# A change to a kernel

A Trainium2 kernel in Tile. Each change is traced through the code before it is run; then its result is given, and at the end why.

## The inputs

From the reference program:

~~~python
D_MODEL = 2048
BATCH = 1
SEQ = 256
DEPTH = 1
GLA_HEADS = 4
GLA_DK = (D_MODEL // 2) // GLA_HEADS
GLA_DV = D_MODEL // GLA_HEADS
GLA_GATE_RANK = 16
GLA_GATE_NORMALIZER = 16.0
GLA_CHUNK = 64
MLA_HEADS = 16
MLA_Q_RANK = D_MODEL // 4
MLA_KV_RANK = 512
MLA_NOPE = 128
MLA_ROPE = 64
MLA_V = 128
ROPE_THETA = 10000.0
Q_BLOCK = 128
FFN_HIDDEN = ((8 * D_MODEL // 3 + 255) // 256) * 256
NORM_EPS = 1e-6
N_MOD = 6
IN_WIDTHS = (GLA_HEADS * GLA_DK, GLA_HEADS * GLA_DK, GLA_HEADS * GLA_DV, GLA_HEADS * GLA_DV,
             GLA_GATE_RANK, MLA_Q_RANK, MLA_KV_RANK, MLA_ROPE, D_MODEL, D_MODEL)
IN_TOTAL = sum(IN_WIDTHS)
DEPTH_2 = 2
HEAD_DIM = 128
RET_HEADS = 6
RET_W = RET_HEADS * HEAD_DIM
RET_CHUNK = 128
DIFF_HEADS = 4
DIFF_QK = HEAD_DIM // 2
DIFF_W = DIFF_HEADS * HEAD_DIM
LRU_W = 768
LRU_BLOCKS = 8
LRU_BW = LRU_W // LRU_BLOCKS
CONV_W = 4
LRU_C = 8.0
D_MIX = RET_W + DIFF_W + LRU_W
D_IN = sum(SPLIT_SIZES)
EPS = 1e-6
_drawn_inputs = setup_inputs
def setup_inputs(seed=0):
    out = dict(first_inputs(seed))
    for name, value in second_inputs(seed + 1).items():
        if name != "x":
            out[name + "_2"] = value
    return out
def setup_inputs(seed=0):
    import zlib
    import numpy as np
    out = dict(_drawn_inputs(seed))
    spreads = {}
    factors = {'norm_mix_g': 5.543,
     'gla_onorm_g': 8.0,
     'mla_q_norm_g': 8.0,
     'mla_kv_norm_g': 8.0,
     'norm_ffn_g': 4.69,
     'lru_ba_2': 49.81,
     'lru_bx_2': 25.188}
    for name, (base, spread) in spreads.items():
        noise = np.random.default_rng([zlib.crc32(name.encode()), seed]).standard_normal(out[name].shape)
        drawn = base * np.exp(spread * noise) if base else spread * noise
        out[name] = __import__('jax').numpy.asarray(drawn.astype(out[name].dtype))
    for name, factor in factors.items():
        out[name] = (out[name] * factor).astype(out[name].dtype)
    return out
~~~

## The kernel

This version passes the check below. Parts that the changes do not touch are left out, as marked.

~~~python
import math
from contextlib import ExitStack
import numpy as np
import concourse.bass as bass
import concourse.tile as tile
from concourse import mybir
from concourse._compat import with_exitstack
F32 = mybir.dt.float32
F32R = mybir.dt.float32r
I32 = mybir.dt.int32
AF = mybir.ActivationFunctionType
ALU = mybir.AluOpType
AX = mybir.AxisListType
PSUM = bass.MemoryType.PSUM
P = 128
S = 256
D = 2048
KT = D // P
NT = S // P
EPS = 1e-6
FFN = 5632
O_Q, O_K, O_V, O_G, O_LAT, O_GA, O_GB = 0, 1024, 2048, 4096, 6144, 7248, 9296
N_LAT = 1104
L_GK, L_CQ, L_CKV, L_KR = 0, 16, 528, 1040
# ... lines 25 to 30 stand in the diff
    ident = np.eye(P, dtype=f)
    i = np.arange(P)
    cmask = np.where(i[None, :] <= i[:, None], 0.0, -1e30).astype(f)
    tri = ((i[:, None] <= i[None, :]) & (i[:, None] // 64 == i[None, :] // 64)).astype(f) / f(16.0)
    jj, ii = i[:, None], i[None, :]
    masks = [((ii // 128 == jj // 128) & (ii // 64 == 1) & (jj // 64 == 0))]
    for g in LEVELS:
        masks.append((ii // (2 * g) == jj // (2 * g)) & (ii // g % 2 == 1) & (jj // g % 2 == 0))
    masks.append(ii == jj)
# ... lines 40 to 45 left out
    rel = (np.arange(S)[None, :] - i[:, None]).astype(np.float64)
    dec = np.where(rel >= 0, np.exp(np.maximum(rel, 0)[None] * lg[:, None, None]), 0.0) * 128.0 ** -0.5
    dec = np.ascontiguousarray(dec.astype(f).transpose(1, 0, 2))
    return {"c_ident": ident, "c_cmask": cmask, "c_tri": tri, "c_gmask": np.ascontiguousarray(gmask),
            "c_inv": inv, "c_decay": dec}
@with_exitstack
def tile_two_blocks(ctx: ExitStack, tc: tile.TileContext, I: dict, out: bass.AP, stop=None):
    nc = tc.nc
    vec, act, pe = nc.vector, nc.scalar, nc.tensor
    pool = lambda name, bufs=1, **k: tc.tile_pool(name=name, bufs=bufs, **k)
# ... lines 56 to 63 stand in the diff
    px = ctx.enter_context(pool("px", 2, space=PSUM))
    def const(name, shape, src):
        t = cp.tile(shape, F32, name=name)
        nc.sync.dma_start(t, src)
        return t
    ident = const("ident", [P, P], I["c_ident"])
    x_in = I["x"][0]
    X = cp.tile([P, NT, D], F32, name="X")
    cs = ExitStack()
    stp = cs.enter_context(pool("stp"))
    stg = stp.tile([P, P], F32, name="stg")
    rows = lambda ap: ap.rearrange("(r p) -> r p", p=P)
    nc.sync.dma_start(stg[0:16], rows(I["c"][0]))
    nc.sync.dma_start(stg[16:32], rows(I["norm_mix_g"][0]))
    nc.sync.dma_start(stg[32:128], rows(I["ada_b"][0]))
    for t in range(NT):
        nc.sync.dma_start(X[:, t], x_in[t * P:(t + 1) * P, :])
    stg2 = stp.tile([64, P], F32, name="stg2")
    nc.sync.dma_start(stg2[0:16], rows(I["norm_ffn_g"][0]))
    for l in range(2):
        nc.sync.dma_start(stg2[16 + 16 * l:32 + 16 * l], rows(I["pre_norm_g_2"][l]))
    nc.sync.dma_start(stg2[48:52], rows(I["mla_q_norm_g"][0]))
    nc.sync.dma_start(stg2[52:56], rows(I["mla_kv_norm_g"][0]))
    nc.sync.dma_start(stg2[56:58], I["diff_subln_g_2"])
    nc.sync.dma_start(stg2[58:62], rows(I["gla_onorm_g"][0]))
    nc.sync.dma_start(stg2[62:64], I["diff_subln_g_2"])
    cmask = const("cmask", [P, P], I["c_cmask"])
    ones = cp.tile([P, P], F32, name="ones")
    vec.memset(ones, 1.0)
    def ptile(pool_, shape, tag):
        return pool_.tile(shape, F32, tag=tag, name=tag)
    def transpose_cols(src, n, w, name):
        ps = ptile(pt, [P, 4, P], "tp")
        pe.transpose(ps[0:w, 0, 0:n], src, ident[0:n, 0:n])
        t = cp.tile([w, n], F32, name=name)
# ... lines 99 to 102 left out
    cs.close()
    cT = cp.tile([P, KT], F32, name="cT")
    act.activation(cT, vc[:, 0:16], AF.Silu)
    g_mix, ada_bT = vc[:, 16:32], vc[:, 32:128]
    g_ffn = vc2[:, 0:16]
# ... lines 108 to 110 left out
    def rstd(ss, n, count, name):
        v = sm.tile([P, n], F32, tag="rs_v" + str(n), name="rs_v")
        y = sm.tile([P, n], F32, tag=name, name=name)
        w = sm.tile([P, n], F32, tag="rs_w" + str(n), name="rs_w")
        vec.tensor_scalar(v, ss, 1.0 / count, EPS, ALU.mult, ALU.add)
        vec.tensor_scalar(y.bitcast(I32), v.bitcast(I32), -0.5, 1597463007.0, ALU.mult, ALU.add)
        for _ in range(3):
            if n == 1:
                vec.tensor_scalar(w, y, y, v, ALU.mult, ALU.mult)
# ... lines 120 to 122 left out
            vec.tensor_scalar(w, w, -0.5, 0.5, ALU.mult, ALU.add)
            if n == 1:
                vec.scalar_tensor_tensor(y, y, w, y, ALU.mult, ALU.add)
# ... lines 126 to 129 left out
    def sumsq(src, dst):
        n = src.shape[-1]
        junk = ev.tile([P, 512], F32, tag="junk", name="junk", bufs=1)
        act.activation(junk[:, 0:n], src, AF.Square, accum_out=dst)
    def row_rstd(ssc, name):
        s = sm.tile([P, 1], F32, tag="ssum", name="ssum")
        vec.reduce_sum(s, ssc, axis=AX.X)
        return rstd(s, 1, D, name)
    def split(H, L, src):
# ... lines 139 to 157 stand in the diff
            gb = blocks[g0:g0 + group]
            W = [wblock(w, r0, nk, n0, nw) for (_, r0, nk) in gb]
            for t in range(NT):
                sl = slice(t * P, (t + 1) * P)
                for bi, (k0, _, nk) in enumerate(gb):
                    H, L = W[bi]
                    for k in range(nk):
                        first = g0 + bi == 0 and k == 0
                        last = g0 + bi == nb - 1 and k == nk - 1
                        o = ps[t][:, 0:nw]
                        pe.matmul(o, AH[:, k0 + k, sl], L[:, k, 0:nw], start=first, stop=False)
                        pe.matmul(o, AH[:, k0 + k, sl], H[:, k, 0:nw], start=False, stop=False)
# ... lines 170 to 175 stand in the diff
        for q in range(n):
            pe.transpose(ps[:, q], src[:, q * P:(q + 1) * P], ident)
        sl = (slice(None), slice(k0, k0 + n), slice(t * P, (t + 1) * P))
        if gain is None:
            split(AH[sl], AL[sl], ps[:, 0:n])
            return
        tmp = ev.tile([P, 4, P], F32, tag="tT", name="tT", bufs=2)
        for q in range(n):
            if shift is None:
                act.mul(tmp[:, q], ps[:, q], gain[:, q:q + 1])
            else:
                act.activation(tmp[:, q], ps[:, q], AF.Identity, scale=gain[:, q:q + 1], bias=shift[:, q:q + 1])
        split(AH[sl], AL[sl], tmp[:, 0:n])
    def norm_to_T(src, r, A, t, gain, shift=None, width=D):
        for c in range(width // 512):
            xs = ev.tile([P, 512], F32, tag="ev", name="xs")
# ... lines 192 to 236 stand in the diff
        tl = lambda name, dt=F32: tp_.tile([P, NT, P], dt, name=name)
        pos_i = tp_.tile([P, 2, NT], I32, name="pos_i")
        pos_f = tp_.tile([P, 2, NT], F32, name="pos_f")
        nc.sync.dma_start(pos_i[:, 0], I["positions"][0].rearrange("(t p) -> p t", p=P))
        nc.sync.dma_start(pos_i[:, 1], I["positions_2"][0].rearrange("(t p) -> p t", p=P))
        inv = tp_.tile([P, P], F32, name="inv")
        nc.sync.dma_start(inv, I["c_inv"][0].partition_broadcast(P))
        vec.tensor_copy(pos_f, pos_i)
        ang = tl("ang")
        for t in range(NT):
            vec.tensor_scalar(ang[:, t, 0:32], inv[:, 0:32], pos_f[:, 0, t:t + 1], None, ALU.mult)
            vec.tensor_scalar(ang[:, t, 32:128], inv[:, 32:128], pos_f[:, 1, t:t + 1], None, ALU.mult)
        MAGIC = 1.5 * 2.0 ** 23
        TWO_PI = 2.0 * math.pi
        def parts(v, bits):
            res = []
            for b in bits:
                e = math.floor(math.log2(abs(v))) - b + 1
                p_ = float(np.float32(round(v / 2.0 ** e) * 2.0 ** e)) if b < 24 else float(np.float32(v))
                res.append(p_)
# ... lines 257 to 260 left out
        def wrap(v):
            vec.tensor_scalar(tmp, v, 1.0 / TWO_PI, MAGIC, ALU.mult, ALU.add)
            vec.tensor_scalar(tmp, tmp, MAGIC, None, ALU.subtract)
            for p_ in C2PI:
                vec.scalar_tensor_tensor(v, tmp, -p_, v, ALU.mult, ALU.add)
        def rnd(dst, src, q):
            vec.tensor_scalar(dst, src, MAGIC * q, None, ALU.add)
            vec.tensor_scalar(dst, dst, MAGIC * q, None, ALU.subtract)
        def fold(v, q):
# ... lines 270 to 273 left out
            acc = tl("fa%d" % int(math.log2(q)))
            vec.tensor_scalar(kk, kk, 1.0 / q, None, ALU.mult)
            vec.tensor_scalar(acc, kk, ca, None, ALU.mult)
            wrap(acc)
            vec.scalar_tensor_tensor(acc, kk, cb, acc, ALU.mult, ALU.add)
            return acc
# ... lines 280 to 287 left out
        vec.tensor_scalar(tmp, ang, -1.0, None, ALU.mult)
        vec.tensor_tensor(tmp, tmp, ang, ALU.max)
        vec.tensor_scalar(tmp, tmp, -1.0, math.pi / 2, ALU.mult, ALU.add)
        act.activation(trig[:, 0], tmp, AF.Sin)
    def rope(dst, src, t, c0, half, nh, tmp):
        cos = trig[:, 0, t, c0:c0 + half].unsqueeze(1)
        sin = trig[:, 1, t, c0:c0 + half].unsqueeze(1).broadcast_to([P, nh, half])
        s4 = src.rearrange("p (h c f) -> p h c f", c=2, f=half)
        d4 = dst.rearrange("p (h c f) -> p h c f", c=2, f=half)
        t4 = tmp.rearrange("p (h c f) -> p h c f", c=2, f=half)
        for c in range(2):
            vec.tensor_mul(d4[:, :, c], s4[:, :, c], cos.broadcast_to([P, nh, half]))
            vec.tensor_mul(t4[:, :, c], s4[:, :, 1 - c], sin)
# ... lines 301 to 319 stand in the diff
        cqT = (mp.tile([P, 4, S], F32R, name="cqh"), mp.tile([P, 4, S], F32R, name="cql"))
        ckT = (mp.tile([P, 4, S], F32R, name="ckh"), mp.tile([P, 4, S], F32R, name="ckl"))
        krT = mp.tile([P, S], F32, name="krT")
        gkT = cp.tile([17, S], F32, name="gkT")
        vec.memset(gkT, 1.0)
        for t in range(NT):
            for (o0, A, g, nm) in ((L_CQ, cqT, g_lq, "r_cq"), (L_CKV, ckT, g_lkv, "r_ck")):
                ss = sm.tile([P, 1], F32, tag="ss" + nm, name="ss")
                sumsq(lat[:, t, o0:o0 + 512], ss)
                norm_to_T(lat[:, t, o0:o0 + 512], rstd(ss, 1, 512, nm), A, t, g, None, 512)
            kr = ev.tile([P, 512], F32, tag="ev", name="kr")
            rope(kr[:, 0:64], lat[:, t, L_KR:L_KR + 64], t, 0, 32, 1, kr[:, 64:128])
            vec.tensor_copy(kr[:, 64:128], kr[:, 0:64])
            ps = ptile(pt, [P, 4, P], "tp")
            pe.transpose(ps[:, 0], kr[:, 0:128], ident)
            vec.tensor_copy(krT[:, t * P:(t + 1) * P], ps[:, 0])
            ps = ptile(pt, [P, 4, P], "tp")
            pe.transpose(ps[0:16, 0], lat[:, t, 0:16], ident)
            vec.tensor_copy(gkT[0:16, t * P:(t + 1) * P], ps[0:16, 0])
# ... lines 339 to 347 stand in the diff
                qr = ev.tile([P, 256], F32, tag="qr", name="qr", bufs=1)
                act.copy(q[:, 0:384], ps)
                q3 = q[:, 0:384].rearrange("p (h f) -> p h f", h=2)
                s4 = q3[:, :, 128:192].rearrange("p h (c f) -> p h c f", c=2)
                d4 = qr[:, 0:128].rearrange("p (h c f) -> p h c f", h=2, c=2)
                t4 = qr[:, 128:256].rearrange("p (h c f) -> p h c f", h=2, c=2)
# ... lines 354 to 360 left out
                pst = ptile(pt, [P, 4, P], "tp")
                pe.transpose(pst[:, 0], q[:, 0:128], ident)
                pe.transpose(pst[:, 1], q[:, 192:320], ident)
                pe.transpose(pst[:, 2], qr[:, 0:128], ident)
                act.copy(qT[:, :, t * P:(t + 1) * P], pst[:, 0:3])
            def ev_kv(t, ps):
                k = ev.tile([P, 512], F32, tag="ev", name="k")
                p4 = ps.rearrange("p (h c f) -> p h c f", h=2, c=2)
                act.copy(k[:, 0:256].rearrange("p (h f) -> p h f", h=2), p4[:, :, 0])
                act.copy(v[:, t], p4[:, :, 1])
                pst = ptile(pt, [P, 4, P], "tp")
                for hh in range(2):
                    pe.transpose(pst[:, hh], k[:, hh * P:(hh + 1) * P], ident)
                act.copy(kT[:, :, t * P:(t + 1) * P], pst[:, 0:2])
            lin(cqT, wuq, pr * 384, 384, ev_q)
            lin(ckT, wukv, pr * 512, 512, ev_kv)
            return qT, kT, v
        def mla_att(pr, qT, kT, v):
            for hh in range(2):
                ps = ptile(px, [P, 512], "px")
                r64 = slice(hh * 64, hh * 64 + 64)
                segs = ((0, 0, 128), (1, 128, 256))
                for (t, o0, nk) in segs:
                    pe.matmul(ps[:, o0:o0 + nk], qT[:, hh, t * P:(t + 1) * P], kT[:, hh, 0:nk], start=True, stop=False)
                    pe.matmul(ps[:, o0:o0 + nk], qT[r64, 2, t * P:(t + 1) * P], krT[r64, 0:nk], start=False, stop=True)
                dg = ps[:, 0:384].rearrange("p (b f) -> p b f", f=P)[:, 0:3:2]
                vec.tensor_tensor(dg, dg, cmask.unsqueeze(1).broadcast_to([P, 2, P]), ALU.add)
                mx = sm.tile([P, 2], F32, tag="mx", name="mx")
                e = ev.tile([P, 384], F32, tag="e", name="e", bufs=2)
                den = sm.tile([P, 2], F32, tag="den", name="den")
                for (t, o0, nk) in segs:
                    vec.reduce_max(mx[:, t:t + 1], ps[:, o0:o0 + nk], axis=AX.X)
                vec.tensor_scalar(mx, mx, -SC, None, ALU.mult)
                for (t, o0, nk) in segs:
                    act.activation(e[:, o0:o0 + nk], ps[:, o0:o0 + nk], AF.Exp, scale=SC, bias=mx[:, t:t + 1],
                                   accum_out=den[:, t:t + 1])
                vec.reciprocal(den, den)
                for (t, o0, nk) in segs:
                    vec.tensor_scalar(e[:, o0:o0 + nk], e[:, o0:o0 + nk], den[:, t:t + 1], None, ALU.mult)
                pst = ptile(pt, [P, 4, P], "tp")
                for b in range(3):
                    pe.transpose(pst[:, b], e[:, b * P:(b + 1) * P], ident)
                pT = ev.tile([P, 3, P], F32, tag="pT", name="pT", bufs=2)
                vec.tensor_copy(pT, pst[:, 0:3])
                po = ptile(px, [P, 512], "px")
                pe.matmul(po[:, 0:256], v[:, 0, hh], pT[:, 0:2].rearrange("p b f -> p (b f)"), start=True, stop=False)
# ... lines 407 to 412 stand in the diff
            if prev is not None:
                mla_att(pr - 1, *prev)
            prev = cur
# ... lines 416 to 430 stand in the diff
        gp = c2.enter_context(pool("glap"))
        gp2 = c2.enter_context(pool("glap2", 2))
        gmask = gp.tile([P, 8, P], F32, name="gmask")
# ... lines 434 to 442 stand in the diff
            nc.sync.dma_start(gkw[0:16], I["gla_gk_w"][0, :, hc])
            nc.sync.dma_start(gkw[16:17], I["gla_gk_b"][0:1, hc])
            for t in range(NT):
                ps = ptile(px, [P, 512], "px")
                z = ps[:, 0:256]
                pe.matmul(z, gkT[:, t * P:(t + 1) * P], gkw, start=True, stop=True)
                e = ev.tile([P, 384], F32, tag="e", name="ge", bufs=2)[:, 0:256]
                u = ev.tile([P, 512], F32, tag="ev", name="gu")
# ... lines 451 to 453 left out
                vec.tensor_scalar(b, e, 1.0, None, ALU.add)
                act.activation(a, b, AF.Ln)
                vec.scalar_tensor_tensor(b, b, -1.0, e, ALU.add, ALU.subtract)
                vec.tensor_sub(a, b, a)
                vec.scalar_tensor_tensor(la[:, t], z, 0.0, a, ALU.min, ALU.add)
            ps = ptile(px, [P, 512], "px")
            for f in range(2):
                for t in range(NT):
                    pe.matmul(ps[:, f * S + t * P:f * S + (t + 1) * P], la[:, t, f * P:(f + 1) * P], tri,
                              start=True, stop=True)
# ... lines 464 to 471 stand in the diff
                    act.copy(q[:, 0:256], ps)
                    pst = ptile(pt, [P, 4, P], "tp")
                    for f_ in range(2):
                        pe.transpose(pst[:, f_], q[:, f_ * P:(f_ + 1) * P], ident)
                    act.copy(qkT[:, 2 * j:2 * j + 2, t * P:(t + 1) * P], pst[:, 0:2])
                return f
            def ev_v(t, ps):
                act.copy(v[:, t], ps)
            lin(h, w_in, O_Q + hd * 256, 256, ev_qk(0))
            lin(h, w_in, O_K + hd * 256, 256, ev_qk(1))
            lin(h, w_in, O_V + hd * 512, 512, ev_v)
            return qkT, v
        def gla_att(hd, bT, qkT, v):
            att = gp.tile([P, 2, P], F32, tag="att", name="att")
            attx = gp.tile([P, P], F32, tag="attx", name="attx")
            q3, k3 = qkT[:, 0:2], qkT[:, 2:4]
# ... lines 488 to 490 left out
            def fold_level(g):
                d = gp2.tile([P, 2, S], F32, tag="gd", name="gd")
                qk = gp2.tile([P, 2, S], F32, tag="gqk", name="gqk")
                b0, b1 = halves(bT, g)
                d0, d1 = halves(d, g)
                n = b0.shape[1]
                last = b0[:, :, g - 1:g].broadcast_to([P, n, g])
                vec.tensor_sub(d0, last, b0)
# ... lines 499 to 504 left out
                k0, k1 = halves(k3, g)
                o0, o1 = halves(qk, g)
                vec.tensor_mul(o0, k0, d0)
# ... lines 508 to 510 left out
            for m in range(4):
                ps = ptile(px, [P, 512], "px")
                for j in range(2):
# ... lines 514 to 519 left out
                    for t in range(NT):
                        sl = slice(t * P, (t + 1) * P)
# ... lines 522 to 525 left out
                for j in range(2):
# ... lines 527 to 529 left out
                    else:
                        ms = ev.tile([P, 256], F32, tag="qr", name="ms", bufs=1)
# ... lines 532 to 534 left out
            d = gp2.tile([P, 2, S], F32, tag="gd", name="gdx")
            qk = gp2.tile([P, 2, S], F32, tag="gqk", name="gqkx")
            for f in range(2):
# ... lines 538 to 540 left out
                vec.tensor_scalar(d[:, f, 0:64], bT[:, f, 0:64], -1.0, e0, ALU.mult, ALU.add)
                vec.tensor_scalar(d[:, f, 0:64], d[:, f, 0:64], e1, None, ALU.add)
                vec.tensor_scalar(d[:, f, 64:128], bT[:, f, 64:128], -1.0, e1, ALU.mult, ALU.add)
                vec.tensor_copy(d[:, f, 128:192], bT[:, f, 128:192])
                vec.tensor_scalar(d[:, f, 192:256], bT[:, f, 192:256], e2, None, ALU.add)
            act.activation(d, d, AF.Exp)
            vec.tensor_mul(qk[:, :, 0:128], k3[:, :, 0:128], d[:, :, 0:128])
            vec.tensor_mul(qk[:, :, 128:256], q3[:, :, 128:256], d[:, :, 128:256])
            ps = ptile(px, [P, 512], "px")
# ... lines 550 to 556 stand in the diff
                    pe.matmul(ps, attx, v[:, 0], start=True, stop=False)
                pe.matmul(ps, att[:, t], v[:, t], start=t == 0, stop=True)
                ss = sm.tile([P, 1], F32, tag="ssgo%d" % t, name="ss")
                act.copy(o[:, t], ps)
                sumsq(ps, ss)
                r = rstd(ss, 1, 512, "r_go%d" % t)
                vec.tensor_scalar(o[:, t], o[:, t], r, None, ALU.mult)
            return o
        def gla_out(hd, o):
            def ev_g(t, ps):
                s = ev.tile([P, 512], F32, tag="ev", name="gs")
# ... lines 568 to 570 left out
            lin(h, w_in, O_G + hd * 512, 512, ev_g)
        prev = None
        for hd in range(4):
            bT = gla_gate(hd)
            pj = gla_proj(hd)
            o = gla_att(hd, bT, *pj)
            gla_out(hd, o)
    if stop == "gla":
        return
# ... lines 580 to 619 stand in the diff
    if stop == "mix":
# ... lines 621 to 632 stand in the diff
            a = new_T(op, "o")
            for j in range(nch):
                cn = (n0 + j) * 512
                sg = {}
                def ev_g1(t, ps):
                    s = ev.tile([P, 512], F32, tag="ev", name="fs")
                    act.activation(s, ps, AF.Silu)
                    sg[t] = s
                def ev_u1(t, ps, j=j):
                    vec.tensor_mul(sg[t], sg[t], ps)
# ... lines 643 to 650 stand in the diff
            for n in range(4):
                def ev_d(t, ps, n=n):
                    c = slice(n * 512, (n + 1) * 512)
                    s = ev.tile([P, 512], F32, tag="ev", name="dg")
                    vec.tensor_mul(s, ps, gf[:, c])
                    vec.tensor_add(X[:, t, c], X[:, t, c], s)
                    if last:
                        sumsq(X[:, t, c], ssx[t][:, n:n + 1])
                blocks = [(k, (n0 * 4 + k) * P, 4) for k in range(0, nch * 4, 4)]
                lin(a, w2, n * 512, 512, ev_d, blocks)
            n0 += nch
    if stop == "ffn":
        return dump()
    c_blk.close()
    def row_bcast(pool_, name, src):
        r = pool_.tile([P, D], F32, name=name)
        nc.sync.dma_start(r, src.partition_broadcast(P))
        return r
    with ExitStack() as c2:
        rowp = c2.enter_context(pool("rowp3"))
        fg = row_bcast(rowp, "fg", I["final_norm_g"])
        ssn = [sm.tile([P, 4], F32, tag="ssn%d" % t, name="ssn") for t in range(NT)]
        for t in range(NT):
            r = row_rstd(ssx[t], "r_x%d" % t)
            for c in range(4):
                sl = slice(c * 512, (c + 1) * 512)
                vec.scalar_tensor_tensor(X[:, t, sl], X[:, t, sl], r, fg[:, sl], ALU.mult, ALU.mult)
                sumsq(X[:, t, sl], ssn[t][:, c:c + 1])
        ssx = ssn
    if stop == "final":
        return dump()
    for l in range(2):
        h = new_T(hp, "h")
        for t in range(NT):
            norm_to_T(X[:, t], row_rstd(ssx[t], "r_x%d" % t), h, t, g_pre[l])
        wi, wo = I["w_in_2"][l], I["w_out_2"][l]
        lam_init = 0.8 - 0.6 * math.exp(-0.3 * l)
        with ExitStack() as c1:
            kp = c1.enter_context(pool("kp%d" % l))
            y = kp.tile([P, NT, D], F32, name="y")
            hl, ro, do = y[:, :, 0:768], y[:, :, 768:1536], y[:, :, 1536:2048]
            sub_g = kp.tile([P, 1], F32, name="sub_g")
            vec.tensor_scalar(sub_g, vc2[:, 56 + l:57 + l], 1.0 - lam_init, None, ALU.mult)
            with ExitStack() as c2:
                up = c2.enter_context(pool("up%d" % l))
                rp = c2.enter_context(pool("rp%d" % l))
                rp2 = c2.enter_context(pool("rp2%d" % l, 2))
                st = up.tile([64, 96], F32, name="st")
                r96 = lambda ap: ap.rearrange("(r p) -> r p", p=96)
                for j in range(4):
                    nc.sync.dma_start(st[8 * j:8 * j + 8], r96(I["lru_conv_w_2"][l, j]))
                for j, nm in enumerate(("lru_conv_b_2", "lru_ba_2", "lru_bx_2", "lru_lambda_2")):
                    nc.sync.dma_start(st[32 + 8 * j:40 + 8 * j], r96(I[nm][l]))
                ps = ptile(pt, [P, 4, P], "tp")
                pe.transpose(ps[0:96, 0, 0:64], st, ident[0:64, 0:64])
# ... lines 706 to 709 left out
                vec.tensor_scalar(ls[:, 0], lam, -1.0, None, ALU.mult)
                vec.tensor_tensor(ls[:, 0], ls[:, 0], lam, ALU.min)
                act.activation(ls[:, 1], ls[:, 0], AF.Exp)
                vec.tensor_scalar(ls[:, 2], ls[:, 1], 2.0, None, ALU.add)
# ... lines 714 to 716 left out
                vec.tensor_scalar(ls[:, 4], ls[:, 3], 2.0 / 17, 2.0 / 15, ALU.mult, ALU.add)
                for c_ in (13, 11, 9, 7, 5, 3, 1):
                    vec.tensor_mul(ls[:, 4], ls[:, 4], ls[:, 3])
                    vec.tensor_scalar(ls[:, 4], ls[:, 4], 2.0 / c_, None, ALU.add)
# ... lines 721 to 725 left out
                vec.tensor_scalar(lsp, ls[:, 5], 8.0, None, ALU.mult)
                vec.tensor_scalar(lsn, ls[:, 5], -8.0, None, ALU.mult)
                lxs = hl
                def ev_lx(c):
                    def f(t, ps):
                        act.copy(lxs[:, t, c * 384:(c + 1) * 384], ps)
                    return f
                for c in range(2):
                    lin(h, wi, U_X + c * 384, 384, ev_lx(c))
                def lru(bq):
                    xp = up.tile([96, 4, S + 3], F32, tag="xp", name="xp")
                    xc = up.tile([96, 4, S], F32, tag="xc", name="xc")
                    rr = up.tile([96, 4, S], F32, tag="rr", name="rr")
                    ii = up.tile([96, 4, S], F32, tag="ii", name="ii")
                    wa = up.tile([96, 4, 96], F32, tag="wa", name="wa")
                    wx = up.tile([96, 4, 96], F32, tag="wx", name="wx")
                    bs = slice(bq * 4, bq * 4 + 4)
                    nc.sync.dma_start(wa, I["lru_wa_2"][l, bs].rearrange("b k j -> k b j"))
                    nc.sync.dma_start(wx, I["lru_wx_2"][l, bs].rearrange("b k j -> k b j"))
                    vec.memset(xp[:, :, 0:3], 0.0)
                    for t in range(NT):
                        ps = ptile(pt, [P, 4, P], "tp")
                        for b in range(4):
                            c0 = (bq * 4 + b) * 96
                            pe.transpose(ps[0:96, b], lxs[:, t, c0:c0 + 96], ident)
                        act.copy(xp[:, :, 3 + t * P:3 + (t + 1) * P], ps[0:96])
                    for b in range(4):
                        bb = bq * 4 + b
                        col = lambda j: lc[:, 8 * j + bb:8 * j + bb + 1]
                        vec.tensor_scalar(xc[:, b], xp[:, b, 0:S], col(0), col(4), ALU.mult, ALU.add)
                        for j in range(1, 4):
                            vec.scalar_tensor_tensor(xc[:, b], xp[:, b, j:j + S], col(j), xc[:, b], ALU.mult, ALU.add)
                        for (w_, dst, j) in ((wa, rr, 5), (wx, ii, 6)):
                            ps = ptile(px, [P, 512], "px")
                            pe.matmul(ps[0:96, 0:S], w_[:, b], xc[:, b], start=True, stop=True)
                            act.activation(dst[:, b], ps[0:96, 0:S], AF.Sigmoid, bias=col(j))
# ... lines 762 to 766 left out
                    sq = xp[:, :, 0:S]
                    act.activation(sq, rr, AF.Square)
                    vec.scalar_tensor_tensor(xc, sq, 1.0, xc, ALU.add, ALU.mult)
                    act.activation(xc, xc, AF.Sqrt)
                    vec.tensor_mul(ii, ii, xc)
                    for b in range(4):
                        vec.tensor_tensor_scan(xc[:, b], rr[:, b], ii[:, b], 0.0, ALU.mult, ALU.add)
                    for t in range(NT):
                        ps = ptile(pt, [P, 4, P], "tp")
                        for b in range(4):
                            pe.transpose(ps[:, b, 0:96], xc[:, b, t * P:(t + 1) * P], ident[0:96, 0:96])
                        act.copy(hl[:, t, bq * 384:(bq + 1) * 384].rearrange("p (b f) -> p b f", b=4), ps[:, :, 0:96])
                decay = rp.tile([P, 3, S], F32, name="decay")
                def ret(c):
                    qkT = rp.tile([P, 6, S], F32, tag="qkT", name="rqkT")
                    v = rp.tile([P, NT, 384], F32, tag="v", name="rv")
                    def ev_qk(j):
                        def f(t, ps):
                            q = ev.tile([P, 512], F32, tag="ev", name="rq")
                            tm = ev.tile([P, 384], F32, tag="e", name="rt", bufs=2)
                            rope(q[:, 0:384], ps, t, 32, 64, 3, tm)
                            pst = ptile(pt, [P, 4, P], "tp")
                            for hh in range(3):
                                pe.transpose(pst[:, hh], q[:, hh * P:(hh + 1) * P], ident)
                            act.copy(qkT[:, 3 * j:3 * j + 3, t * P:(t + 1) * P], pst[:, 0:3])
# ... lines 792 to 835 left out
                qkT = rp.tile([P, 2, 4, S], F32, tag="qkT", name="dqkT")
                dv = rp.tile([P, NT, 512], F32, tag="v", name="dv")
                def ev_dqk(j):
                    def f(t, ps):
                        q = ev.tile([P, 512], F32, tag="ev", name="dq")
                        tm = ev.tile([P, 512], F32, tag="ev", name="dt")
                        rope(q, ps, t, 96, 32, 8, tm)
                        pst = ptile(pt, [P, 4, P], "tp")
                        for hh in range(4):
                            pe.transpose(pst[:, hh], q[:, hh * P:(hh + 1) * P], ident)
                        act.copy(qkT[:, j, :, t * P:(t + 1) * P], pst)
# ... lines 847 to 853 left out
                for hh in range(4):
                    es = []
                    den = sm.tile([P, 4], F32, tag="dden", name="dden")
                    for cc in range(2):
# ... lines 858 to 863 left out
                        dg = ps[:, 0:384].rearrange("p (b f) -> p b f", f=P)[:, 0:3:2]
# ... lines 865 to 880 left out
                    pst = ptile(pt, [P, 4, P], "tp")
# ... lines 882 to 897 left out
            with ExitStack() as c2:
                rowp = c2.enter_context(pool("rowp4%d" % l))
                mT = new_T(rowp, "o")
                def ev_gate(o, k0, nk, gain=None):
                    def f(t, ps):
                        s = ev.tile([P, 512], F32, tag="ev", name="gt")[:, 0:nk * P]
                        act.activation(s, ps, AF.Silu)
                        vec.tensor_mul(s, s, o[:, t])
                        to_T(s, mT, k0, t, nk, gain)
# ... lines 907 to 912 left out
                blocks = [(k, k * P, 4) for k in (12, 8, 4, 0)]
# ... lines 914 to 921 left out
                ssx = [sm.tile([P, 4], F32, tag="ssc%d" % t, name="ssx") for t in range(NT)]
# ... lines 923 to 954 left out
~~~

## The check

Each version is built for the chip and then run in the instruction-level simulator with its race detector on. The run must end, and the outputs must be finite and agree with the reference within bounds. A version can fail by a data race, a semaphore race, a deadlock, NaN or inf, wrong values, a read of memory that it has not written, or a refusal by the build. The simulator fills memory that was never written with NaN and refuses most reads of bytes that still belong to an earlier tile. Tile gives a tile its slot at its first write; tiles of one tag take their slots in the order in which the code first writes them, while other ready work may be reordered; a deadlock over slots is found when the kernel is built.

## Change 1, to the kernel above

~~~diff
--- before.py
+++ after.py
@@ -25,6 +25,7 @@
 R_Q, R_K, R_V, R_G = 0, 768, 1536, 2304
 D_Q, D_K, D_V, D_G = 3072, 3584, 4096, 4608
 U_X, U_G = 5120, 5888
+BK, RB, WB = 2, 4, 6
 LEVELS = (32, 16, 8, 4, 2, 1)
 def shape_constants():
     f = np.float32
@@ -56,8 +57,8 @@
     outf = out[0]
     cp = ctx.enter_context(pool("cp"))
     sm = ctx.enter_context(pool("sm", 2))
-    rawp = ctx.enter_context(pool("rawp", 2))
-    wp = ctx.enter_context(pool("wp", 4))
+    rawp = ctx.enter_context(pool("rawp", RB))
+    wp = ctx.enter_context(pool("wp", WB))
     ev = ctx.enter_context(pool("ev", 3))
     pm = ctx.enter_context(pool("pm", 4, space=PSUM))
     pt = ctx.enter_context(pool("pt", 2, space=PSUM))
@@ -139,19 +140,22 @@
         act.copy(H, src)
         vec.tensor_sub(L, src, H.bitcast(F32))
     def wload(w, r0, nk, n0, nw):
-        r = rawp.tile([P, 4, 512], F32, tag="raw", name="raw")
+        r = rawp.tile([P, BK, 512], F32, tag="raw", name="raw")
         nc.sync.dma_start(r[:, 0:nk, 0:nw], w[r0:r0 + nk * P, n0:n0 + nw].rearrange("(k p) n -> p k n", p=P))
         return r
     def wblock(w, r0, nk, n0, nw):
         r = wload(w, r0, nk, n0, nw)
-        H = wp.tile([P, 4, 512], F32R, tag="wh", name="wh")
-        L = wp.tile([P, 4, 512], F32R, tag="wl", name="wl")
+        H = wp.tile([P, BK, 512], F32R, tag="wh", name="wh")
+        L = wp.tile([P, BK, 512], F32R, tag="wl", name="wl")
         split(H[:, 0:nk, 0:nw], L[:, 0:nk, 0:nw], r[:, 0:nk, 0:nw])
         return H, L
+    hook = [False]
     def lin(A, w, n0, nw, evac, blocks=None, group=2):
         AH, AL = A
         if blocks is None:
             blocks = [(k, k * P, 4) for k in range(0, AH.shape[1], 4)]
+        blocks = [(k0 + i, r0 + i * P, min(BK, nk - i)) for (k0, r0, nk) in blocks for i in range(0, nk, BK)]
+        group = group * 4 // BK
         ps = [ptile(pm, [P, 512], "pm") for _ in range(NT)]
         nb = len(blocks)
         for g0 in range(0, nb, group):
@@ -170,6 +174,8 @@
                         pe.matmul(o, AL[:, k0 + k, sl], H[:, k, 0:nw], start=False, stop=last)
                 if g0 + group >= nb:
                     evac(t, ps[t][:, 0:nw])
+            if hook[0]:
+                ada_step()
     def to_T(src, A, k0, t, n=4, gain=None, shift=None):
         AH, AL = A
         ps = ptile(pt, [P, 4, P], "tp")
@@ -192,45 +198,43 @@
             vec.tensor_scalar(xs, src[:, c * 512:(c + 1) * 512], r, None, ALU.mult)
             to_T(xs, A, c * 4, t, 4, gain[:, c * 4:c * 4 + 4], None if shift is None else shift[:, c * 4:c * 4 + 4])
     ada_w = I["ada_w"][0]
-    def ada_acc(pool_, n0):
-        acc = pool_.tile([P, 512], F32, tag="acc", name="acc", bufs=2)
-        for kg in range(4):
-            r = wload(ada_w, kg * 512, 4, n0, 512)
-            for k in range(4):
-                col = cT[:, kg * 4 + k:kg * 4 + k + 1]
+    def ada_steps(ci, n):
+        acc = ap.tile([P, 512], F32, tag="acc", name="acc", bufs=2)
+        for kg in range(KT // BK):
+            r = wload(ada_w, kg * BK * P, BK, ci * D + n * 512, 512)
+            for k in range(BK):
+                col = cT[:, kg * BK + k:kg * BK + k + 1]
                 if kg == 0 and k == 0:
                     vec.tensor_scalar(acc, r[:, k], col, None, ALU.mult)
                 else:
                     vec.scalar_tensor_tensor(acc, r[:, k], col, acc, ALU.mult, ALU.add)
-        return acc
-    def ada_cols(pool_, ci, n, dst):
-        acc = ada_acc(pool_, ci * D + n * 512)
+            if kg < KT // BK - 1:
+                yield
         ps = ptile(px, [P, 512], "px")
         for q in range(4):
             pe.matmul(ps[:, q:q + 1], acc[:, q * P:(q + 1) * P], ones[:, 0:1], start=True, stop=True)
-        vec.tensor_add(dst[:, n * 4:n * 4 + 4], ps[:, 0:4], ada_bT[:, ci * 16 + n * 4:ci * 16 + n * 4 + 4])
-    def ada_row(pool_, ci, n, dst):
-        acc = ada_acc(pool_, ci * D + n * 512)
+        c = slice(n * 4, n * 4 + 4)
+        vec.tensor_add(mod[:, ci, c], ps[:, 0:4], ada_bT[:, ci * 16 + n * 4:ci * 16 + n * 4 + 4])
+        g = {1: g_mix, 4: g_ffn}.get(ci)
+        if g is not None:
+            vec.scalar_tensor_tensor(mod[:, ci, c], mod[:, ci, c], 1.0, g[:, c], ALU.add, ALU.mult)
+        yield
+    late = (0 for ci in (2, 4, 3, 5) for n in range(4) for _ in ada_steps(ci, n))
+    def ada_step():
+        next(late, None)
+    def gate_row(ci, n, dst):
+        dg = ev.tile([P, 4, P], F32, tag="tT", name="dg", bufs=2)
+        for q in range(4):
+            vec.tensor_scalar(dg[:, q], ident, mod[:, ci, n * 4 + q:n * 4 + q + 1], None, ALU.mult)
         ps = ptile(px, [P, 512], "px")
-        pe.matmul(ps, ones, acc, start=True, stop=True)
-        vec.tensor_add(dst[:, n * 512:(n + 1) * 512], ps, dst[:, n * 512:(n + 1) * 512])
-    mod = cp.tile([P, 4, KT], F32, name="mod")
-    with ExitStack() as c2:
-        ap = c2.enter_context(pool("ap"))
-        for n in range(4):
-            ada_cols(ap, 1, n, mod[:, 1])
-            ada_cols(ap, 0, n, mod[:, 0])
-    vec.scalar_tensor_tensor(mod[:, 1], mod[:, 1], 1.0, g_mix, ALU.add, ALU.mult)
+        pe.matmul(ps, ones, dg.rearrange("p q n -> p (q n)"), start=True, stop=True)
+        vec.tensor_copy(dst, ps)
+    mod = cp.tile([P, 6, KT], F32, name="mod")
+    ap = ctx.enter_context(pool("ap"))
     hp = ctx.enter_context(pool("hp"))
     def new_T(pool_, name, kt=KT):
         return (pool_.tile([P, kt, S], F32R, tag=name + "h", name=name + "h"),
                 pool_.tile([P, kt, S], F32R, tag=name + "l", name=name + "l"))
-    h = new_T(hp, "h")
-    for t in range(NT):
-        ssc = sm.tile([P, 4], F32, tag="ssc%d" % t, name="ssc")
-        for c in range(4):
-            sumsq(X[:, t, c * 512:(c + 1) * 512], ssc[:, c:c + 1])
-        norm_to_T(X[:, t], row_rstd(ssc, "r_x%d" % t), h, t, mod[:, 1], mod[:, 0])
     trig = cp.tile([P, 2, NT, P], F32, name="trig")
     with ExitStack() as c2:
         tp_ = c2.enter_context(pool("trigp"))
@@ -301,19 +305,55 @@
         vec.tensor_sub(d4[:, :, 0], d4[:, :, 0], t4[:, :, 0])
         vec.tensor_add(d4[:, :, 1], d4[:, :, 1], t4[:, :, 1])
     w_in = I["w_in"][0]
+    dp = ctx.enter_context(pool("dp", space=bass.MemoryType.DRAM))
+    ga_dram = dp.tile([NT, 4, P, 512], F32, name="ga_dram")
     c_blk = ExitStack()
     op = c_blk.enter_context(pool("op"))
-    dp = ctx.enter_context(pool("dp", space=bass.MemoryType.DRAM))
-    m_dram = dp.tile([NT, 4, P, 512], F32, name="m_dram")
+    h = new_T(hp, "h")
+    xT = op.tile([P, KT, S], F32, tag="oh", name="xT")
+    lat = op.tile([P, NT, N_LAT], F32, tag="ol", name="lat")
+    for t in range(NT):
+        ssc = sm.tile([P, 4], F32, tag="ssc%d" % t, name="ssc")
+        for c in range(4):
+            sumsq(X[:, t, c * 512:(c + 1) * 512], ssc[:, c:c + 1])
+        r = row_rstd(ssc, "r_x%d" % t)
+        for c in range(4):
+            xs = ev.tile([P, 512], F32, tag="ev", name="xs")
+            vec.tensor_scalar(xs, X[:, t, c * 512:(c + 1) * 512], r, None, ALU.mult)
+            ps = ptile(pt, [P, 4, P], "tp")
+            for q in range(4):
+                pe.transpose(ps[:, q], xs[:, q * P:(q + 1) * P], ident)
+            act.copy(xT[:, c * 4:c * 4 + 4, t * P:(t + 1) * P], ps)
+    with ExitStack() as c2:
+        gap = c2.enter_context(pool("gap"))
+        gap2 = c2.enter_context(pool("gap2", 2))
+        ga = gap.tile([P, NT, D], F32, name="ga")
+        cols = [(O_LAT + c * 368, 368, lat, c * 368, 0) for c in range(3)]
+        cols += [(O_GB + c * 512, 512, X, c * 512, 1) for c in range(4)]
+        cols += [(O_GA + c * 512, 512, ga, c * 512, 2) for c in range(4)]
+        for g in range(4):
+            for ci in (1, 0):
+                for _ in ada_steps(ci, g):
+                    pass
+            ht = gap2.tile([P, 4, S], F32, tag="ht", name="ht")
+            for k in range(4):
+                kt = g * 4 + k
+                vec.tensor_scalar(ht[:, k], xT[:, kt], mod[:, 1, kt:kt + 1], mod[:, 0, kt:kt + 1], ALU.mult, ALU.add)
+            ks = slice(g * 4, g * 4 + 4)
+            split(h[0][:, ks], h[1][:, ks], ht)
+            for (n0, nw, part, c0, kind) in cols:
+                def ev_part(t, ps):
+                    pa = part[:, t, c0:c0 + nw]
+                    if g == 0:
+                        act.copy(pa, ps)
+                        return
+                    vec.tensor_add(pa, ps, pa)
+                    if g == 3 and kind:
+                        act.activation(pa, pa, AF.Sigmoid)
+                        if kind == 2:
+                            nc.sync.dma_start(ga_dram[t, c0 // 512], pa)
+                lin(h, w_in, n0, nw, ev_part, [(g * 4, g * 512, 4)], 1)
     oT = new_T(op, "o")
-    Xf = X.rearrange("p t d -> p (t d)")
-    lat = Xf[:, 0:NT * N_LAT].rearrange("p (t d) -> p t d", t=NT)
-    def ev_lat(c):
-        def f(t, ps):
-            act.copy(lat[:, t, c * 368:c * 368 + 368], ps)
-        return f
-    for c in range(3):
-        lin(h, w_in, O_LAT + c * 368, 368, ev_lat(c))
     with ExitStack() as c2:
         mp = c2.enter_context(pool("mlap"))
         mp2 = c2.enter_context(pool("mlap2", 2))
@@ -339,9 +379,8 @@
         wuq, wukv = I["mla_wuq"][0], I["mla_wukv"][0]
         SC = 192.0 ** -0.5
         def mla_proj(pr):
-            b0 = (2208, 0)[pr % 2]
-            qT = Xf[:, b0:b0 + 768].rearrange("p (b s) -> p b s", b=3)
-            kT = Xf[:, b0 + 768:b0 + 1280].rearrange("p (b s) -> p b s", b=2)
+            qT = mp2.tile([P, 3, S], F32, tag="qT", name="qT")
+            kT = mp2.tile([P, 2, S], F32, tag="kT", name="kT")
             v = mp2.tile([P, NT, 2, P], F32, tag="v", name="v")
             def ev_q(t, ps):
                 q = ev.tile([P, 512], F32, tag="ev", name="q")
@@ -407,6 +446,7 @@
                 pe.matmul(po[:, 128:256], v[:, 1, hh], pT[:, 2], start=False, stop=True)
                 kt = pr * 2 + hh
                 split(oT[0][:, kt], oT[1][:, kt], po[:, 0:256])
+        hook[0] = True
         prev = None
         for pr in range(8):
             cur = mla_proj(pr)
@@ -416,15 +456,9 @@
         mla_att(7, *prev)
         mla_wo = I["mla_wo"][0]
         for n in range(4):
-            sg = {}
-            def ev_gb(t, ps):
-                s = ev.tile([P, 512], F32, tag="ev", name="sg")
-                act.activation(s, ps, AF.Sigmoid)
-                sg[t] = s
             def ev_mo(t, ps, n=n):
-                vec.tensor_mul(sg[t], ps, sg[t])
-                nc.sync.dma_start(m_dram[t, n], sg[t])
-            lin(h, w_in, O_GB + n * 512, 512, ev_gb)
+                c = slice(n * 512, (n + 1) * 512)
+                vec.tensor_mul(X[:, t, c], ps, X[:, t, c])
             lin(oT, mla_wo, n * 512, 512, ev_mo)
     oT = new_T(op, "o")
     with ExitStack() as c2:
@@ -434,9 +468,8 @@
         nc.sync.dma_start(gmask, I["c_gmask"])
         tri = gp.tile([P, P], F32, name="tri")
         nc.sync.dma_start(tri, I["c_tri"])
-        xv = lambda i, k: Xf[:, i * 1024:(i + 1) * 1024].rearrange("p (k n) -> p k n", k=k)
         def gla_gate(hd):
-            la = Xf[:, 3072:3584].rearrange("p (t n) -> p t n", t=NT)
+            la = gp.tile([P, NT, 256], F32, tag="la", name="la")
             bT = gp2.tile([P, 2, S], F32, tag="bT", name="bT")
             gkw = gp.tile([17, 256], F32, tag="gkw", name="gkw")
             hc = slice(hd * 256, (hd + 1) * 256)
@@ -464,8 +497,8 @@
             vec.tensor_copy(bT, ps.rearrange("p (f s) -> p f s", f=2))
             return bT
         def gla_proj(hd):
-            qkT = xv(0, 4)
-            v = xv(1, NT)
+            qkT = gp.tile([P, 4, S], F32, tag="qkT", name="qkT")
+            v = gp.tile([P, NT, 512], F32, tag="gv", name="gv")
             def ev_qk(j):
                 def f(t, ps):
                     q = ev.tile([P, 512], F32, tag="ev", name="gq")
@@ -550,7 +583,7 @@
             for f in range(2):
                 pe.matmul(ps[:, 0:P], qk[:, f, 0:P], qk[:, f, P:2 * P], start=f == 0, stop=f == 1)
             vec.tensor_scalar(attx, ps[:, 0:P], 1.0 / 16.0, None, ALU.mult)
-            o = xv(2, NT)
+            o = gp.tile([P, NT, 512], F32, tag="go", name="go")
             for t in range(NT):
                 ps = ptile(px, [P, 512], "px")
                 if t == 1:
@@ -580,40 +613,30 @@
     gla_wo, w_out = I["gla_wo"][0], I["w_out"][0]
     with ExitStack() as c2:
         rowp = c2.enter_context(pool("rowp"))
-        gm = rowp.tile([P, D], F32, name="gm")
-        nc.sync.dma_start(gm, I["ada_b"][0, 2 * D:3 * D].partition_broadcast(P))
-        for n in range(4):
-            ada_row(rowp, 2, n, gm)
-        sga = X
-        for n in range(4):
-            def ev_ga(t, ps, n=n):
-                act.activation(sga[:, t, n * 512:(n + 1) * 512], ps, AF.Sigmoid)
-            lin(h, w_in, O_GA + n * 512, 512, ev_ga)
         mT = new_T(hp, "h")
         for n in range(4):
             def ev_go(t, ps, n=n):
                 c = slice(n * 512, (n + 1) * 512)
                 s = ev.tile([P, 512], F32, tag="ev", name="mg")
-                mr = rowp.tile([P, 512], F32, tag="xr", name="mr", bufs=2)
-                nc.sync.dma_start(mr, m_dram[t, n])
-                vec.tensor_mul(s, ps, sga[:, t, c])
-                vec.tensor_add(s, s, mr)
+                gr = rowp.tile([P, 512], F32, tag="xr", name="gr", bufs=2)
+                nc.sync.dma_start(gr, ga_dram[t, n])
+                vec.tensor_mul(s, ps, gr)
+                vec.tensor_add(s, s, X[:, t, c])
                 to_T(s, mT, n * 4, t)
             lin(oT, gla_wo, n * 512, 512, ev_go)
         ssx = [sm.tile([P, 4], F32, tag="ssc%d" % t, name="ssx") for t in range(NT)]
         for n in range(4):
-            def ev_wo(t, ps, n=n):
+            gm = rowp.tile([P, 512], F32, tag="gm", name="gm", bufs=2)
+            gate_row(2, n, gm)
+            def ev_wo(t, ps, n=n, gm=gm):
                 c = slice(n * 512, (n + 1) * 512)
                 xr = rowp.tile([P, 512], F32, tag="xr", name="xr", bufs=2)
                 nc.sync.dma_start(xr, x_in[t * P:(t + 1) * P, c])
                 s = ev.tile([P, 512], F32, tag="ev", name="yg")
-                vec.tensor_mul(s, ps, gm[:, c])
+                vec.tensor_mul(s, ps, gm)
                 vec.tensor_add(X[:, t, c], s, xr)
                 sumsq(X[:, t, c], ssx[t][:, n:n + 1])
             lin(mT, w_out, n * 512, 512, ev_wo)
-            ada_cols(rowp, 4, n, mod[:, 3])
-            ada_cols(rowp, 3, n, mod[:, 2])
-    vec.scalar_tensor_tensor(mod[:, 3], mod[:, 3], 1.0, g_ffn, ALU.add, ALU.mult)
     def dump():
         for t in range(NT):
             nc.sync.dma_start(outf[t * P:(t + 1) * P, :], X[:, t])
@@ -621,12 +644,11 @@
         return dump()
     h = new_T(hp, "h")
     for t in range(NT):
-        norm_to_T(X[:, t], row_rstd(ssx[t], "r_x%d" % t), h, t, mod[:, 3], mod[:, 2])
+        norm_to_T(X[:, t], row_rstd(ssx[t], "r_x%d" % t), h, t, mod[:, 4], mod[:, 3])
     w1, w2 = I["ffn_w_in"][0], I["ffn_w_down"][0]
     with ExitStack() as c2:
         rowp = c2.enter_context(pool("rowp2"))
         gf = rowp.tile([P, D], F32, name="gf")
-        nc.sync.dma_start(gf, I["ada_b"][0, 5 * D:6 * D].partition_broadcast(P))
         n0 = 0
         thirds = (4, 4, 3)
         for ti, nch in enumerate(thirds):
@@ -643,8 +665,9 @@
                     to_T(sg[t], a, j * 4, t)
                 lin(h, w1, cn, 512, ev_g1)
                 lin(h, w1, FFN + cn, 512, ev_u1)
-                if ti == 0:
-                    ada_row(rowp, 5, j, gf)
+            if ti == 0:
+                for n in range(4):
+                    gate_row(5, n, gf[:, n * 512:(n + 1) * 512])
             last = ti == len(thirds) - 1
             if last:
                 ssx = [sm.tile([P, 4], F32, tag="ssc%d" % t, name="ssx") for t in range(NT)]
~~~

### Trace

1. Hunks in order.
 - `BK, RB, WB = 2, 4, 6`: new constants. Only `rawp` (bufs 4) and `wp` (bufs 6) use RB and WB.
 - `wload`/`wblock`: raw, wh and wl shrink to [P, 2, 512], 4 KiB per slot.
 - `lin`: blocks are cut to BK k-tiles, `group = group * 4 // BK`, and a hook calls `ada_step()`.
 - `ada_steps`, `late` and `gate_row`: a generator fills `mod` [P, 6, KT]; tags acc, raw, px, tT.
 - Projections up front: `xT` (tag oh), `lat` (tag ol), `ga`, `ht`, and X reused for the gb gate; `ga_dram` in DRAM.
 - MLA and GLA: qT, kT, la, qkT, gv and go become pool tiles instead of views of X; `hook[0] = True`.
 - Mix: reads `ga_dram`; `gm` comes from `gate_row(2, ...)`; the in-place ada columns for shift and scale are removed.
 - FFN: the norm reads `mod[:, 4]` and `mod[:, 3]`; `gf` comes from `gate_row(5, ...)`.

2. Space. raw is 4 x 4 = 16 KiB, and wh plus wl are 6 x 2 x 4 = 48 KiB; before they were 16 and 64 KiB. So 16 KiB is freed. `ap` now stays open, at 2 x 2 = 4 KiB. hp and op hold 32 KiB each. In the GLA scope the new tiles la 2, qkT 4, gv 4 and go 4 add 14 KiB. A rough GLA total is cp 22, sm 2, raw 16, w 48, ev 19, ap 4, hp 32, op 32 and GLA pools 33, about 208 KiB. The Trainium skill's SBUF page gives about 208 KiB usable, so this needs bytes. The exact total needs the small tiles in left-out lines and the padding, so it cannot be formed exactly.

3. The printed GLA pools: gmask 4096, tri 512, la 2048, gkw 1024, qkT 4096, gv 4096, go 4096, att 1024, attx 512 make 21504. The glap2 tags bT, gd and gqk make 2 x 6144 = 12288. Sum 33792. The others: raw 16384, w 49152, acc 4096, h 32768, o 32768 make 135168. ev: ev 6144, junk 2048, tT 4096, qr 1024, e 3072, pT 3072 make 19456. cp: X 16384, ident, cmask and ones 1536, vc 512, vc2 256, cT 64, mod 384, trig 2048, gkT 1024 make 22208. All together 210624 bytes plus sm. 208 KiB is 212992. The sm tags are [P, 1] to [P, 8] pairs, tens of bytes each, about 2 KiB in all if each is padded. The sum is tight; the printed lines show no overflow, and a residual risk stays.

4. Are the o tags safe? `xT` and `lat` are first written before `oT`. `oT[0][:, kt]` and `oT[1][:, kt]` are first written in `mla_att`. The last read of `lat` is `pe.transpose(ps[0:16, 0], lat[:, t, 0:16], ident)`, before any `mla_proj`. The last read of `xT` is the `ht` loop at g = 3. A slot is given at first write, so those reads come earlier in code and the releases can occur.

5. Early projections. For g = 0, `ada_steps(1, 0)` and `ada_steps(0, 0)` are exhausted, so `mod[:, 1, 0:4]` and `mod[:, 0, 0:4]` exist before `ht` reads them; g = 3 does the same for 12:16. `lin` receives `[(g * 4, g * 512, 4)]`, which splits into (0, 0, 2) and (2, 256, 2) for g = 0. With group 1 * 4 // 2 = 2 there is one trip. g = 0 copies and later g add, so `pa` is always written first. X is overwritten only after both token tiles were transposed; Tile orders those accesses. `ga` is stored after its sigmoid, and `gr` reads `ga_dram`, a tracked DRAM tile.

6. `gate_row`: the diagonal tiles times `ones` (stationary) give each column's mod value in every row, [P, 512], one bank. The operands are fp32 SBUF and the output PSUM. It is legal. It reads `mod[:, ci, n * 4 + q]`. Who writes ci 2, 4, 3 and 5? Only `late`, advanced by `ada_step()`.

7. Yields. In `ada_steps`, `KT // BK` is 16 // 2 = 8. `if kg < KT // BK - 1: yield` gives 7 yields, and the closing `yield` follows the write of `mod`, 8 in all. Each `next(late, None)` advances one. Four ci times four n times 8 is 128 steps. The order (2, 4, 3, 5) makes ci 2 complete at 32, ci 4 at 64, ci 3 at 96 and ci 5 at 128.

8. How often is the hook called? Its indentation places it in the `g0` loop, beside `for t`, so once per group. The default group is 2 * 4 // 2 = 4 blocks of 2 k-tiles. A 16-k-tile operand has 8 blocks, thus 2 trips; a 4-k-tile operand has 2 blocks, thus 1 trip. After `hook[0] = True`:
 - `mla_proj`: two lins of 4 k-tiles, 8 pairs, 16 calls.
 - mla_wo: 4 x 2 = 8, total 24.
 - GLA: per head q, k, v and g, 4 x 2 = 8; four heads 32, total 56.
 - gla_wo: 8, total 64.
 - w_out: 8, total 72.

9. Is `gate_row(2, n, gm)` served? Its first use is after 64 calls, and ci 2 needs 32. Closed. Is `mod[:, 4]` served at the FFN norm? It needs 64 and 72 are done. Closed.

10. Is `mod[:, 3]` served? At 72 calls, 64 went to ci 2 and 4, and 8 to (3, 0). So only `mod[:, 3, 0:4]` is written. Then `norm_to_T(X[:, t], ..., h, t, mod[:, 4], mod[:, 3])` runs c = 0 to 3, and c = 1 passes `shift[:, 4:8]`. `act.activation(..., bias=shift[:, q:q + 1])` reads `mod[:, 3, 4]`, which no earlier instruction has written. No line drains `late`; the removed `ada_cols(rowp, 3, n, mod[:, 2])` was the old guarantee. Tile's dependencies follow traced order, so a later write cannot supply this read.

11. Does something else fill it? `mod` is allocated in `cp` with no memset, and the early loop writes only ci 0 and 1. With 4 k-tiles per block the count would have been 64 steps, below 72; at BK = 2 it doubles while the groups per lin stay the same. So the gap is real.

12. The later reads are short too. By the end of the first FFN third there are 4 x 2 x 2 = 16 more calls, 88 in all, and `gate_row(5, ...)` needs 128. `mod[:, 5]` is wholly unwritten then.

13. Slots of W: a group holds 4 of the 6 wh and wl slots, and the next group's blocks wait for matmuls that need nothing later. The ada loads take raw slots whose readers are VectorE ops only. No cycle shows.

14. Weighing: the unwritten shift columns are met on every schedule, at the first FFN norm, c = 1. The simulator holds NaN there, and the defect is a read of bytes nobody wrote; a NaN report at that point is the near alternative. Space is tight but not shown to overflow. The forecast is a read of never-written memory.

Verdict before the run: it reads memory that it has not written, or goes out of bounds (chance of passing: 4 in 100).

### Result

The version read memory that it had not written, or went out of bounds.

~~~text
RuntimeError: Attempt to read data for sbuf tensor mod_115 (id: 15) accessed memory that's uninitialized
~~~

## Trying a fix

Step 10 found it, and step 12 its twin. The message's `mod_115` is `mod`: 72 steps taken, 96 needed for `mod[:, 3]`, later 88 against 128 for `mod[:, 5]`. BK doubled the steps but not the calls, so each call must advance `4 // BK` steps; this serves both readers.

~~~diff
--- before.py
+++ after.py
@@ -222,5 +222,6 @@
     late = (0 for ci in (2, 4, 3, 5) for n in range(4) for _ in ada_steps(ci, n))
     def ada_step():
-        next(late, None)
+        for _ in range(4 // BK):
+            next(late, None)
     def gate_row(ci, n, dst):
         dg = ev.tile([P, 4, P], F32, tag="tT", name="dg", bufs=2)
~~~

The 72 calls before the FFN norm now offer 144 steps against 128, so ci 2 ends at call 16, ci 4 at 32, ci 3 at 48 and ci 5 at 64, each before its reader. No tile is added; two raw loads follow each group, read only by VectorE, and acc and px are released in order. A fault in the reordered projections or the last block could still be hidden. Chance of passing: 88 in 100.

The patched version passed the check.

The pass bears out that the norm and both `gate_row` uses now read written columns; that all 128 steps end before them follows from the count. The patched version was not run on a chip. It cures the fault, adds no wait of its own and keeps the hook. The work is spread less far: call 64, the last of `gla_wo`, takes the last step, and the calls in `w_out` have none left to take. Draining `late` before the norm is another place.

## Why change 1 failed

The rule: a read needs an earlier write in the code's order, and a queue advanced by a hook gives that only as far as its steps have run. It comes from the code's order and the message. Before the change, `ada_cols(rowp, 3, n, mod[:, 2])` filled the shift columns directly ahead of the norm. By the code, a chip would add whatever SBUF held as shift, so results would be wrong; not run.

The trace in hindsight. Steps 7, 8 and 10 decided it and hold on a recount. Step 12's further gap is real, though 88 is the count at `gate_row(5, ...)` and not, as the step words it, at the end of the first third, whose down projections add 8 calls after it; the patched version lacks the gap, since all 128 steps end with `gla_wo`. The space doubt of steps 2 and 3 rested on tiles in left-out lines; the run reached execution, so the build accepted the space, and no deadlock over slots arose, as step 13 expected.

To carry over. When work is moved into a generator advanced by a hook, count its yields against the hook calls made before each first read of its results, and recount when a change, such as a new block size, alters either number.
